# A change to a kernel

A Trainium2 kernel in Tile for eight cores. Each change is traced through the code before it is run; then its result is given, and at the end why.

## The reference

~~~python
import jax, jax.numpy as jnp
from jax import lax
import numpy as np
D_MODEL = 2048
BATCH = 1
SEQ = 256
DEPTH = 1
MIX_WIDTH = D_MODEL
POOL_WIDTH = D_MODEL // 2
POOL_WINDOWS = (2, 4, 8, 16)
N_POOL_GROUPS = len(POOL_WINDOWS)
POOL_GROUP_DIM = POOL_WIDTH // N_POOL_GROUPS
HGRN_WIDTH = MIX_WIDTH - POOL_WIDTH
HGRN_EXPAND = 128
HGRN_HEADS = HGRN_WIDTH // HGRN_EXPAND
HGRN_HEAD_I = HGRN_WIDTH // HGRN_HEADS
HGRN_QK = HGRN_HEADS * HGRN_EXPAND
IN_WIDTH = POOL_WIDTH + 2 * HGRN_QK + 2 * HGRN_WIDTH
CHUNK = 64
D_FF = 5632
N_MOD = 9
EPS = 1e-6
kernel_name = "hybrid_pool_hgrn2_macaron_adaln"
def rmsnorm(x, w):
    xf = x.astype(jnp.float32)
    y = xf * lax.rsqrt(jnp.mean(xf * xf, axis=-1, keepdims=True) + EPS)
    return (y * w.astype(jnp.float32)).astype(x.dtype)
def modulate(h, shift, scale):
    return h * (1.0 + scale[:, None, :]) + shift[:, None, :]
def swiglu(h, w_gate, w_up, w_down):
    return (jax.nn.silu(h @ w_gate) * (h @ w_up)) @ w_down
def causal_multiscale_pool(u):
    B, S, G, Cg = u.shape
    uf = u.astype(jnp.float32)
    wmax = max(POOL_WINDOWS)
    cs = jnp.cumsum(uf, axis=1)
    csp = jnp.pad(cs, ((0, 0), (wmax, 0), (0, 0), (0, 0)))
    t = jnp.arange(S)
    means = []
    for g, w in enumerate(POOL_WINDOWS):
        win = csp[:, wmax:, g] - csp[:, wmax - w:wmax - w + S, g]
        cnt = jnp.minimum(t + 1, w).astype(jnp.float32)
        means.append(win / cnt[None, :, None])
    mean = jnp.stack(means, axis=2)
    return (mean - uf).astype(u.dtype)
def hgrn2_chunk_scan(q, k, v, logf):
    B, S, H, Dk = q.shape
    Dv = v.shape[-1]
    N = S // CHUNK
    def to_chunks(a):
        return a.reshape(B, N, CHUNK, H, a.shape[-1]).transpose(1, 0, 3, 2, 4)
    qc, kc, vc, gc = to_chunks(q), to_chunks(k), to_chunks(v), to_chunks(logf)
    causal = jnp.tril(jnp.ones((CHUNK, CHUNK), dtype=bool))
    def step(s_prev, inp):
        qb, kb, vb, gb = inp
        b = jnp.cumsum(gb, axis=2)
        diff = b[:, :, :, None, :] - b[:, :, None, :, :]
        decay = jnp.exp(jnp.where(causal[:, :, None], diff, -jnp.inf))
        attn = jnp.einsum('bhtd,bhsd,bhtsd->bhts', qb, kb, decay)
        o = (jnp.einsum('bhts,bhsv->bhtv', attn, vb)
             + jnp.einsum('bhtd,bhdv->bhtv', qb * jnp.exp(b), s_prev))
        b_last = b[:, :, -1:, :]
        s_new = (jnp.exp(b_last[:, :, 0, :])[..., None] * s_prev
                 + jnp.einsum('bhsd,bhsv->bhdv', kb * jnp.exp(b_last - b), vb))
        return s_new, o
    s0 = jnp.zeros((B, H, Dk, Dv), jnp.float32)
    _, o = lax.scan(step, s0, (qc, kc, vc, gc))
    return o.transpose(1, 0, 3, 2, 4).reshape(B, S, H, Dv)
def setup_float32(seed: int = 0) -> dict:
    key = jax.random.key(0)
    ks = jax.random.split(key, 20)
    L, D = DEPTH, D_MODEL
    nrm = jax.random.normal
    return {
        "x": nrm(ks[0], (BATCH, SEQ, D), jnp.float32),
        "c": nrm(ks[1], (BATCH, D), jnp.float32),
        "w_ada": nrm(ks[2], (L, D, N_MOD * D), jnp.float32) * (0.5 * D ** -0.5),
        "b_ada": nrm(ks[3], (L, N_MOD * D), jnp.float32) * 0.01,
        "norm1_w": 1.0 + 0.02 * nrm(ks[4], (L, D), jnp.float32),
        "ffn1_gate": nrm(ks[5], (L, D, D_FF), jnp.float32) * D ** -0.5,
        "ffn1_up": nrm(ks[6], (L, D, D_FF), jnp.float32) * D ** -0.5,
        "ffn1_down": nrm(ks[7], (L, D_FF, D), jnp.float32) * D_FF ** -0.5,
        "norm2_w": 1.0 + 0.02 * nrm(ks[8], (L, D), jnp.float32),
        "w_in": nrm(ks[9], (L, D, IN_WIDTH), jnp.float32) * D ** -0.5,
        "pool_w": nrm(ks[10], (L, N_POOL_GROUPS, POOL_GROUP_DIM, POOL_GROUP_DIM), jnp.float32) * POOL_GROUP_DIM ** -0.5,
        "pool_scale": 1.0 + 0.1 * nrm(ks[11], (L, POOL_WIDTH), jnp.float32),
        "lb_logits": 0.1 * nrm(ks[12], (L + 1, HGRN_QK), jnp.float32),
        "gnorm_w": 1.0 + 0.02 * nrm(ks[13], (L, HGRN_HEAD_I), jnp.float32),
        "w_out": nrm(ks[14], (L, MIX_WIDTH, D), jnp.float32) * MIX_WIDTH ** -0.5,
        "norm3_w": 1.0 + 0.02 * nrm(ks[15], (L, D), jnp.float32),
        "ffn2_gate": nrm(ks[16], (L, D, D_FF), jnp.float32) * D ** -0.5,
        "ffn2_up": nrm(ks[17], (L, D, D_FF), jnp.float32) * D ** -0.5,
        "ffn2_down": nrm(ks[18], (L, D_FF, D), jnp.float32) * D_FF ** -0.5,
        "final_norm_w": 1.0 + 0.02 * nrm(ks[19], (D,), jnp.float32),
    }
def reference_float32(x, c, w_ada, b_ada, norm1_w, ffn1_gate, ffn1_up, ffn1_down, norm2_w, w_in,
              pool_w, pool_scale, lb_logits, gnorm_w, w_out, norm3_w, ffn2_gate, ffn2_up,
              ffn2_down, final_norm_w):
    B, S, _ = x.shape
    p = jax.nn.softmax(lb_logits.astype(jnp.float32), axis=0)
    lb_all = jnp.cumsum(p, axis=0) - p[0]
    c_act = jax.nn.silu(c)
    splits = [POOL_WIDTH, POOL_WIDTH + HGRN_QK, POOL_WIDTH + 2 * HGRN_QK,
              POOL_WIDTH + 2 * HGRN_QK + HGRN_WIDTH]
    for l in range(DEPTH):
        mod = c_act @ w_ada[l] + b_ada[l]
        sh1, sc1, g1, sh2, sc2, g2, sh3, sc3, g3 = jnp.split(mod, N_MOD, axis=-1)
        h = modulate(rmsnorm(x, norm1_w[l]), sh1, sc1)
        x = x + 0.5 * g1[:, None, :] * swiglu(h, ffn1_gate[l], ffn1_up[l], ffn1_down[l])
        h = modulate(rmsnorm(x, norm2_w[l]), sh2, sc2)
        z = h @ w_in[l]
        zp, zq, zf, zi, zg = jnp.split(z, splits, axis=-1)
        u = zp.reshape(B, S, N_POOL_GROUPS, POOL_GROUP_DIM)
        pooled = causal_multiscale_pool(u)
        y_pool = (jnp.einsum('bsgc,gcd->bsgd', pooled, pool_w[l]).reshape(B, S, POOL_WIDTH)
                  * pool_scale[l])
        lb = lb_all[l + 1]
        forget = lb + (1.0 - lb) * jax.nn.sigmoid(zf.astype(jnp.float32))
        qh = jax.nn.silu(zq.astype(jnp.float32)).reshape(B, S, HGRN_HEADS, HGRN_EXPAND)
        kh = (1.0 - forget).reshape(B, S, HGRN_HEADS, HGRN_EXPAND)
        gh = jnp.log(forget).reshape(B, S, HGRN_HEADS, HGRN_EXPAND)
        vh = zi.astype(jnp.float32).reshape(B, S, HGRN_HEADS, HGRN_HEAD_I)
        o = hgrn2_chunk_scan(qh, kh, vh, gh)
        o = rmsnorm(o, gnorm_w[l]) * jax.nn.silu(
            zg.astype(jnp.float32).reshape(B, S, HGRN_HEADS, HGRN_HEAD_I))
        y_hgrn = o.reshape(B, S, HGRN_WIDTH).astype(x.dtype)
        mix = jnp.concatenate([y_pool.astype(x.dtype), y_hgrn], axis=-1) @ w_out[l]
        x = x + g2[:, None, :] * mix
        h = modulate(rmsnorm(x, norm3_w[l]), sh3, sc3)
        x = x + 0.5 * g3[:, None, :] * swiglu(h, ffn2_gate[l], ffn2_up[l], ffn2_down[l])
    return rmsnorm(x, final_norm_w)
_drawn_inputs = setup_float32
def setup_float32(seed=0):
    import zlib
    import numpy as np
    out = dict(_drawn_inputs(seed))
    spreads = {}
    factors = {'b_ada': 5.355,
     'norm1_w': 8.0,
     'norm2_w': 8.0,
     'pool_scale': 9.099,
     'lb_logits': 8.0,
     'gnorm_w': 27.175,
     'norm3_w': 31.44,
     'final_norm_w': 25.599}
    for name, (base, spread) in spreads.items():
        noise = np.random.default_rng([zlib.crc32(name.encode()), seed]).standard_normal(out[name].shape)
        drawn = base * np.exp(spread * noise) if base else spread * noise
        out[name] = __import__('jax').numpy.asarray(drawn.astype(out[name].dtype))
    for name, factor in factors.items():
        out[name] = (out[name] * factor).astype(out[name].dtype)
    return out
def setup_inputs():
    return {k: jnp.asarray(v).astype(jnp.bfloat16) for k, v in setup_float32(0).items()}
def reference(**inputs):
    out = reference_float32(**{k: v.astype(jnp.float32) for k, v in inputs.items()})
    return jax.tree.map(lambda v: v.astype(jnp.bfloat16), out)
~~~

## The kernel

This version passes the check below. Parts that the changes do not touch are left out, as marked.

~~~python
from contextlib import ExitStack
import numpy as np
import ml_dtypes
import concourse.bass as bass
import concourse.tile as tile
from concourse import mybir
BF = mybir.dt.bfloat16
F32 = mybir.dt.float32
AF = mybir.ActivationFunctionType
OP = mybir.AluOpType
AX = mybir.AxisListType
G = [list(range(8))]
D = 2048
EPS = 1e-6
WINDOWS = (2, 4, 8, 16)
LO_LEVELS = (16, 8, 4, 2, 1)
# ... lines 17 to 35 left out
def _mask_table():
    p = np.arange(128) % 32
    t = np.arange(32)
    m = np.zeros((128, 6, 32), np.float32)
    for l, b in enumerate(LO_LEVELS):
# ... lines 41 to 53 stand in the diff
        if len(last) >= 3:
            tc.add_manual_dep(
                d.ins, last[-3].ins.name,
                mybir.DependencyInfo(mybir.DependencyClass.Sync, mybir.DependencyReason.DATA),
                reason="bulk loads stay few in flight")
        last.append(d)
        return d
    with tc.sbuf_pool(name="one", bufs=1) as one, tc.sbuf_pool(name="rot", bufs=2) as rot, \
            tc.sbuf_pool(name="ada", bufs=3) as adap, \
            tc.psum_pool(name="gu", bufs=6) as pgu, tc.psum_pool(name="mm", bufs=2) as pmm:
        def S(shape, dt, name):
            return one.tile(shape, dt, name=name)
        wbuf = S([128, 16 * 1408], BF, "wbuf")
        gu1 = gu2 = wbuf[:].rearrange("p (k f) -> p k f", k=16)
        wi = wbuf[:, 12288:].rearrange("p (k j f) -> p k j f", k=16, j=5)
        stage = ExitStack()
        cur = [stage.enter_context(tc.sbuf_pool(name="first", bufs=1))]
        def L(shape, dt, name):
            return cur[0].tile(shape, dt, name=name)
        def next_stage(name):
# ... lines 74 to 103 stand in the diff
        nc.vector.memset(onesf[:], 1.0)
        epsc = S([128, 1], F32, "epsc")
        nc.vector.memset(epsc[:], EPS)
        act = S([128, 6, 256], BF, "act")
# ... lines 108 to 110 left out
        xT = S([128, 2, 256], F32, "xT")
        send = [S([128, 8, 256], BF, f"send{c}") for c in range(2)]
        rb = [S([128, 8, 256], BF, f"rb{c}") for c in range(2)]
        ub = [S([128, 8, 256], BF, f"ub{c}") for c in range(2)]
        mrecv = S([128, 8, 4], F32, "mrecv")
        shrecv = [S([128, 8, 2], F32, f"shrecv{i}") for i in range(2)]
        ssrecv = [S([128, 8, 2], F32, f"ssrecv{i}") for i in range(3)]
        mod = S([128, 9, 2], F32, "mod")
        cols = S([128, 47], F32, "cols")
        cact = S([128, 16], BF, "cact")
# ... lines 121 to 127 stand in the diff
            for c in range(2):
                for k in range(16):
# ... lines 130 to 141 stand in the diff
        nc.vector.reciprocal(out=ce[:], in_=ce[:])
        nc.vector.tensor_mul(out=cact[:], in0=ce[:], in1=cols[:, 0:16])
# ... lines 144 to 176 stand in the diff
                load(wd[:, k, :], src[64 + 128 * k:192 + 128 * k, :])
            load(wd[64:128, 5, :], src[0:64, :])
        def coll(n, shared):
            return tc.collective(replica_groups=G, shared_outs=[s[:] for s in shared], sems=n)
        def gather(cc, i, out, in_, pat="R p f -> S p R f"):
            inc = cc.remote_dma_broadcast_einops(out[:], in_, remote_sem=cc.sems[i], repeat=pat)
            cc.wait_inc(cc.sems[i], inc, acquire=[out[:]])
        def a2a(cc, i, out, in_):
            inc = cc.remote_dma_broadcast_einops(out[:], in_[:], remote_sem=cc.sems[i], rearrange="R p S f -> S p R f")
            cc.wait_inc(cc.sems[i], inc, acquire=[out[:]])
        wo = S([128, 3, D], BF, "wo")
        pw = S([128, 256], BF, "pw")
        def ffn_gu(w, rhs, evac, order):
            tiles = [pgu.tile([128, 2, 256], F32, name="gu") for _ in range(6)]
            def mm(i, kt, st, sp):
# ... lines 192 to 229 left out
        def tok_rstd(recv, name):
            rc = S([128, 2], F32, name)
            nc.vector.tensor_reduce(out=rc[:], in_=recv[:].rearrange("p r t -> p t r"), axis=AX.X, op=OP.add)
            rstd(rc[:], rc[:], 1.0 / D)
            return rc
        identf = S([128, 128], F32, "identf")
        nc.vector.tensor_copy(out=identf[:], in_=ident[:])
        def bcast_rows(rc, name):
            ps = pmm.tile([128, 512], F32, name="mm")
            for T in range(2):
                dg = rot.tile([128, 128], F32, name="dg")
                nc.vector.tensor_scalar_mul(out=dg[:], in0=identf[:], scalar1=rc[:, T:T + 1])
                nc.tensor.matmul(ps[:, 128 * T:128 * T + 128], lhsT=onesf[:], rhs=dg[:], start=True, stop=True)
            o = S([128, 256], F32, name)
            nc.scalar.copy(out=o[:], in_=ps[:, 0:256])
            return o
        half_g = S([128, 2, 2], F32, "half_g")
        amul = S([128, 3, 2], F32, "amul")
        def down(c):
            for q in range(4):
                ps = pgu.tile([128, 2, 256], F32, name="gu")
                for h in range(2):
                    kt = 2 * (2 * q + h) + c
                    for k in range(6):
                        nc.tensor.matmul(ps[:, h, :], lhsT=wd[:, k, 128 * kt:128 * kt + 128], rhs=act[:, k, :],
                                         start=h == 0 and k == 0, stop=h == 1 and k == 5, skip_group_check=True)
                eng = nc.vector.tensor_copy if q % 2 == 0 else nc.scalar.copy
                eng(out=send[c][:, 2 * q:2 * q + 2, :], in_=ps[:])
        with coll(7, [mrecv, shrecv[0]] + rb + ub + [ssrecv[0]]) as cc:
# ... lines 259 to 269 stand in the diff
                nc.vector.tensor_scalar(out=xnT[:, kt, :], in0=xnT[:, kt, :], scalar1=mrecv[:, r_, c_:c_ + 1],
# ... lines 271 to 276 stand in the diff
                    held.append(ps)
                    return
                lo = i - 1 if i else 5
                nc.scalar.activation(out=sg1[0:64, i, :], in_=ps[64:128, 0, :], func=AF.Silu)
                nc.scalar.activation(out=sg1[64:128, lo, :], in_=ps[0:64, 0, :], func=AF.Silu)
                nc.vector.tensor_mul(out=act[:, i, :], in0=ps[:, 1, :], in1=sg1[:, i, :])
# ... lines 283 to 301 stand in the diff
            load(pw[:], ins["pool_w"][0].rearrange("g c d -> (g c) d")[bass.ds(pid * 128, 128), :])
            ada_mm(3, wa[2])
            pss = pmm.tile([128, 512], F32, name="mm")
# ... lines 305 to 314 left out
        def sh_cols(recv, name):
            t = S([128, 16], BF, name)
            nc.vector.tensor_copy(out=t[:], in_=recv[:].rearrange("p r c -> p (r c)"))
            return t
# ... lines 319 to 484 stand in the diff
        pl = L([128, 256], BF, "pl")
        nc.scalar.copy(out=pl[:], in_=pp[:, 0:256])
        py = pmm.tile([128, 2, 256], F32, name="mm")
        for h in range(2):
            nc.tensor.matmul(py[:, h, :], lhsT=pw[:, 128 * h:128 * h + 128], rhs=pl[:], start=h == 0, stop=h == 1,
                             skip_group_check=True)
        yp = L([128, 2, 256], BF, "yp")
        for h in range(2):
            nc.scalar.mul(out=yp[:, h, :], in_=py[:, h, :], mul=cols[:, 45 + h:46 + h])
        with coll(6, rb + ub + [ssrecv[1], shrecv[1]]) as cc:
            wa = [ada_load(5), ada_load(7), ada_load(6)]
# ... lines 496 to 504 stand in the diff
                    for k, y in enumerate((yp[:, 0, :], yp[:, 1, :], yh[:])):
                        for h in range(2):
                            kt = 2 * (2 * q + h) + c
                            nc.tensor.matmul(ps[:, h, :], lhsT=wo[:, k, 128 * kt:128 * kt + 128], rhs=y,
                                             start=h == 0 and k == 0, stop=h == 1 and k == 2, skip_group_check=True)
# ... lines 510 to 517 stand in the diff
                u = rot.tile([128, 256], BF, name="u")
                nc.vector.tensor_scalar_mul(out=u[:], in0=xT[:, c, :], scalar1=amul[:, 2, c:c + 1])
                gather(cc, 2 + c, ub[c], u[:])
# ... lines 521 to 524 left out
        psb3 = pmm.tile([128, 512], F32, name="mm")
# ... lines 526 to 532 left out
        rb3 = bcast_rows(rc3, "rb3")
        sg2 = L([128, 6, 256], BF, "sg")
        gmix = L([128, 256], F32, "gmix")
        def evac2(i, ps):
# ... lines 537 to 545 left out
            nc.scalar.activation(out=sg2[64:128, lo, :], in_=gf[0:64, 0, :], func=AF.Silu, bias=bg[0:64, :])
            nc.vector.scalar_tensor_tensor(out=act[:, i, :], in0=gf[:, 1, :], scalar=b3[:, 2 * i + 1:2 * i + 2],
                                           in1=sg2[:, i, :], op0=OP.add, op1=OP.mult)
# ... lines 549 to 557 stand in the diff
            for c in range(2):
                down(c)
                a2a(cc, c, rb[c], send[c])
            pss = pmm.tile([128, 512], F32, name="mm")
# ... lines 562 to 568 stand in the diff
                yt = rot.tile([128, 256], BF, name="yt")
                nc.vector.tensor_copy(out=yt[:], in_=pt[:])
                gather(cc, 2 + c, ub[c], yt[:])
                sumsq_mm(c, pss)
            send_ss(cc, 4, pss, ssrecv[2])
        rc4 = tok_rstd(ssrecv[2], "rc4")
        of = L([128, 2, 8, 2, 128], BF, "of")
# ... lines 576 to 582 stand in the diff
            nc.sync.dma_start(out=outs[0][0, 128 * T:128 * T + 128, :],
                              in_=of[:, T].rearrange("p r c d -> p (r c d)"))
        stage.close()
~~~

## The check

Each version is built for the chip and then run in the instruction-level simulator with its race detector on. The run must end, and the outputs must be finite and agree with the reference within bounds. A version can fail by a data race, a semaphore race, a deadlock, NaN or inf, wrong values, a read of memory that it has not written, or a refusal by the build. The simulator fills memory that was never written with NaN and refuses most reads of bytes that still belong to an earlier tile. Tile gives a tile its slot at its first write; tiles of one tag take their slots in the order in which the code first writes them, while other ready work may be reordered; a deadlock over slots is found when the kernel is built. The race detector takes semaphore waits and drains, with what follows from them, as order. Queue order serves between TensorE's matmuls and transposes, except in the row-tile case below; on another engine it does not order a compute instruction's write after an earlier compute instruction's read, whatever the distance. It also counts as data races, when nothing orders them, two engines on one PSUM bank and 32-partition quadrant, reads included; two matmuls from different row tiles of one tiling mode into one bank and quadrant; and two Pool instructions in which different Q7 cores both read or both write the same 16 partitions, the cores being counted from each operand's start partition. A wait on an engine's compute instruction covers its earlier compute instructions. Most reads of SBUF or PSUM bytes last written under another tensor's name are refused, padding included.

## Change 1, to the kernel above

~~~diff
--- before.py
+++ after.py
@@ -41,13 +41,44 @@
         same = (p[:, None] // (2 * b)) == (t[None, :] // (2 * b))
         m[:, l] = same & ((p[:, None] % (2 * b)) < b) & ((t[None, :] % (2 * b)) >= b)
     m[:, 5] = p[:, None] == t[None, :]
-    return m
+    return m.astype(ml_dtypes.bfloat16), (np.arange(128)[:, None] // 32 == np.arange(128)[None, :] // 32).astype(ml_dtypes.bfloat16)
+def _decay_table():
+    cols = []
+    def level(B):
+        q, k = [], []
+        for t in range(128):
+            base = t // (2 * B) * 2 * B
+            m = base + B - 1
+            v = np.zeros(128, np.float32)
+            if t > m:
+                v[m + 1:t + 1] = 1
+                q.append(v)
+            else:
+                v[t + 1:m + 1] = 1
+                k.append(v)
+        cols.extend(q + k)
+    for B in LO_LEVELS:
+        level(B)
+    for B in (64, 32):
+        level(B)
+    for t in range(128):
+        v = np.zeros(128, np.float32)
+        v[t + 1:] = 1
+        cols.append(v)
+    for t in range(128):
+        v = np.zeros(128, np.float32)
+        v[:t + 1] = 1
+        cols.append(v)
+    return np.stack(cols, 1).astype(ml_dtypes.bfloat16)
 def kernel(tc, ins, outs):
     nc = tc.nc
     pid = nc.partition_id()
     t_ident = nc.inline_tensor(np.eye(128, dtype=ml_dtypes.bfloat16), name="c_ident")
     t_pool = nc.inline_tensor(_pool_table(), name="c_pool")
-    t_mask = nc.inline_tensor(_mask_table(), name="c_mask")
+    masks = _mask_table()
+    t_mask = nc.inline_tensor(masks[0], name="c_mask")
+    t_bmask = nc.inline_tensor(masks[1], name="c_bmask")
+    t_decay = nc.inline_tensor(_decay_table(), name="c_decay")
     last = []
     def load(out, in_):
         d = nc.sync.dma_start(out=out, in_=in_)
@@ -74,30 +105,37 @@
             stage.close()
             cur[0] = stage.enter_context(tc.sbuf_pool(name=name, bufs=1, reuse_waits="tile"))
         ident = S([128, 128], BF, "ident")
-        sm = L([47, 128], BF, "sm")
-        nc.scalar.dma_start(out=ident[:], in_=t_ident[:, :])
-        nc.scalar.dma_start(out=sm[0:16, :], in_=ins["c"][0].rearrange("(a b) -> a b", b=128))
+        sma = L([36, 128], BF, "sma")
+        smb = L([11, 128], BF, "smb")
+        x_in = ins["x"][0]
+        xt = L([128, 2, D], BF, "xt")
+        for T in range(2):
+            load(xt[:, T, :], x_in[128 * T:128 * T + 128, :])
         own = lambda ap: ap[bass.ds(pid * 256, 256)].rearrange("(a b) -> a b", b=128)
         bada = ins["b_ada"][0].rearrange("(j f) -> j f", j=9)
+        nc.scalar.dma_start(out=sma[0:16, :], in_=ins["c"][0].rearrange("(a b) -> a b", b=128))
+        nc.scalar.dma_start(out=ident[:], in_=t_ident[:, :])
         for c in range(2):
-            nc.scalar.dma_start(out=sm[24 + 9 * c:33 + 9 * c, :], in_=bada[:, bass.ds(pid * 256 + 128 * c, 128)])
-        nc.scalar.dma_start(out=sm[16:18, :], in_=own(ins["norm1_w"][0]))
-        x_in = ins["x"][0]
-        xt = L([128, 2, D], BF, "xt")
-        for T in range(2):
-            load(xt[:, T, :], x_in[128 * T:128 * T + 128, :])
+            nc.scalar.dma_start(out=sma[16 + 9 * c:25 + 9 * c, :], in_=bada[:, bass.ds(pid * 256 + 128 * c, 128)])
+        nc.scalar.dma_start(out=sma[34:36, :], in_=own(ins["norm1_w"][0]))
+        mask = S([128, 6, 32], BF, "mask")
+        bmask = S([128, 128], BF, "bmask")
+        ptab = S([128, 2, 256], BF, "ptab")
+        decay = S([128, 1152], BF, "decay")
         xo = L([128, 2, 256], BF, "xo")
-        nc.scalar.dma_start(out=xo[:], in_=x_in[:, bass.ds(pid * 256, 256)].rearrange("(a p) d -> p a d", p=128))
-        nc.scalar.dma_start(out=sm[18:20, :], in_=own(ins["norm2_w"][0]))
-        nc.scalar.dma_start(out=sm[20:22, :], in_=own(ins["norm3_w"][0]))
-        nc.scalar.dma_start(out=sm[22:24, :], in_=own(ins["final_norm_w"]))
-        nc.scalar.dma_start(out=sm[42:43, :], in_=ins["gnorm_w"][:, :])
-        nc.scalar.dma_start(out=sm[43:45, :], in_=ins["lb_logits"][:, bass.ds(pid * 128, 128)])
-        nc.scalar.dma_start(out=sm[45:47, :], in_=ins["pool_scale"][0, bass.ds((pid // 2) * 256, 256)].rearrange("(a b) -> a b", b=128))
-        mask = S([128, 6, 32], F32, "mask")
-        nc.scalar.dma_start(out=mask[:], in_=t_mask[:, :, :])
-        ptab = S([128, 2, 256], BF, "ptab")
-        nc.scalar.dma_start(out=ptab[:], in_=t_pool[bass.ds(pid // 2, 1), :, :].rearrange("o (a p) t -> p (o a) t", p=128))
+        def late_smalls():
+            sy = nc.sync.dma_start
+            sy(out=xo[:], in_=x_in[:, bass.ds(pid * 256, 256)].rearrange("(a p) d -> p a d", p=128))
+            sy(out=smb[0:2, :], in_=own(ins["norm2_w"][0]))
+            sy(out=smb[2:4, :], in_=own(ins["norm3_w"][0]))
+            sy(out=smb[4:6, :], in_=own(ins["final_norm_w"]))
+            sy(out=smb[6:7, :], in_=ins["gnorm_w"][:, :])
+            sy(out=smb[7:9, :], in_=ins["lb_logits"][:, bass.ds(pid * 128, 128)])
+            sy(out=smb[9:11, :], in_=ins["pool_scale"][0, bass.ds((pid // 2) * 256, 256)].rearrange("(a b) -> a b", b=128))
+            sy(out=mask[:], in_=t_mask[:, :, :])
+            sy(out=bmask[:], in_=t_bmask[:, :])
+            sy(out=ptab[:], in_=t_pool[bass.ds(pid // 2, 1), :, :].rearrange("o (a p) t -> p (o a) t", p=128))
+            sy(out=decay[:], in_=t_decay[:, :])
         ones = S([128, 128], BF, "ones")
         nc.vector.memset(ones[:], 1.0)
         onesf = S([128, 128], F32, "onesf")
@@ -121,7 +159,9 @@
         w_ada = ins["w_ada"][0]
         def ada_load(j):
             w = adap.tile([128, 16, 256], BF, name="wada")
-            load(w[:], w_ada[:, bass.ds(pid * 256 + j * D, 256)].rearrange("(k p) f -> p k f", p=128))
+            src = w_ada[:, bass.ds(pid * 256 + j * D, 256)].rearrange("(k p) f -> p k f", p=128)
+            for h in range(2):
+                load(w[:, 8 * h:8 * h + 8, :], src[:, 8 * h:8 * h + 8, :])
             return w
         def ada_mm(j, w):
             ps = pmm.tile([128, 512], F32, name="mm")
@@ -130,12 +170,12 @@
                     nc.tensor.matmul(ps[:, c:c + 1], lhsT=w[:, k, 128 * c:128 * c + 128], rhs=cact[:, k:k + 1],
                                      start=k == 0, stop=k == 15)
             for c in range(2):
-                b = 24 + 9 * c + j
+                b = 16 + 9 * c + j
                 nc.vector.tensor_add(out=mod[:, j, c:c + 1], in0=ps[:, c:c + 1], in1=cols[:, b:b + 1])
         wa = [ada_load(1), ada_load(0)]
         pst = pmm.tile([128, 1024], BF, name="mm")
-        nc.tensor.transpose(pst[:, 0:47], sm[:], ident[0:47, 0:47])
-        nc.vector.tensor_copy(out=cols[:], in_=pst[:, 0:47])
+        nc.tensor.transpose(pst[:, 0:36], sma[:], ident[0:36, 0:36])
+        nc.vector.tensor_copy(out=cols[:, 0:36], in_=pst[:, 0:36])
         ce = L([128, 16], F32, "ce")
         nc.scalar.activation(out=ce[:], in_=cols[:, 0:16], func=AF.Exp, scale=-1.0)
         nc.vector.tensor_scalar_add(out=ce[:], in0=ce[:], scalar1=1.0)
@@ -144,33 +184,35 @@
         def rstd(out, ms, scale):
             nc.scalar.activation(out=out, in_=ms, func=AF.Ln, scale=scale, bias=epsc[:])
             nc.scalar.activation(out=out, in_=out, func=AF.Exp, scale=-0.5)
-        junk = L([128, D], BF, "junk")
+        def preload(func, after):
+            d = rot.tile([128, 1], F32, name="tbl")
+            p0 = 0 if after.shape[0] == 128 else 64
+            nc.scalar.activation(out=d[p0:p0 + after.shape[0], :], in_=after, func=func)
         ss0 = L([128, 2], F32, "ss0")
+        junk = L([128, 2, D], BF, "junk")
+        nc.scalar.activation(out=junk[:, 0, :], in_=xt[:, 0, :], func=AF.Square, accum_out=ss0[:, 0:1])
+        nc.vector.scalar_tensor_tensor(out=junk[:, 1, :], in0=xt[:, 1, :], scalar=1.0, in1=xt[:, 1, :],
+                                       op0=OP.mult, op1=OP.mult, accum_out=ss0[:, 1:2])
         xnT = L([128, 16, 256], BF, "xnT")
         for T in range(2):
-            nc.scalar.activation(out=junk[:], in_=xt[:, T, :], func=AF.Square, accum_out=ss0[:, T:T + 1])
             rstd(ss0[:, T:T + 1], ss0[:, T:T + 1], 1.0 / D)
             nc.vector.tensor_scalar_mul(out=xt[:, T, :], in0=xt[:, T, :], scalar1=ss0[:, T:T + 1])
         for q in range(4):
             ps = pgu.tile([128, 4, 256], BF, name="gu")
-            for k in range(4):
-                for T in range(2):
+            for T in range(2):
+                for k in range(4):
                     kt = 4 * q + k
                     nc.tensor.transpose(ps[:, k, 128 * T:128 * T + 128], xt[:, T, 128 * kt:128 * kt + 128], ident[:])
-            eng = nc.vector.tensor_copy if q % 2 == 0 else nc.scalar.copy
+            eng = nc.scalar.copy if q % 2 == 0 else nc.vector.tensor_copy
             eng(out=xnT[:, 4 * q:4 * q + 4, :], in_=ps[:])
-        pso = pgu.tile([128, 2, 256], BF, name="gu")
-        for c in range(2):
-            for T in range(2):
-                nc.tensor.transpose(pso[:, c, 128 * T:128 * T + 128], xo[:, T, 128 * c:128 * c + 128], ident[:])
-        nc.vector.tensor_copy(out=xT[:], in_=pso[:])
         def load_gu(w, gname, uname):
             for half in range(2):
                 for par in range(2):
-                    ks = slice(8 * half + par, 8 * half + par + 7, 2)
-                    for gi, nm in enumerate((gname, uname)):
-                        src = ins[nm][0].rearrange("(k p) f -> p k f", p=128)
-                        load(w[:, ks, 704 * gi:704 * gi + 704], src[:, ks, :])
+                    for e in range(2):
+                        ks = slice(8 * half + 4 * e + par, 8 * half + 4 * e + par + 3, 2)
+                        for gi, nm in enumerate((gname, uname)):
+                            src = ins[nm][0].rearrange("(k p) f -> p k f", p=128)
+                            load(w[:, ks, 704 * gi:704 * gi + 704], src[:, ks, :])
         def load_down(nm):
             src = ins[nm][0]
             for k in range(5):
@@ -259,11 +301,12 @@
             for j, w in zip((1, 0), wa):
                 ada_mm(j, w)
             msend = S([128, 4], F32, "msend")
-            nc.vector.scalar_tensor_tensor(out=msend[:, 0:2], in0=mod[:, 1, :], scalar=1.0, in1=cols[:, 16:18],
+            nc.vector.scalar_tensor_tensor(out=msend[:, 0:2], in0=mod[:, 1, :], scalar=1.0, in1=cols[:, 34:36],
                                            op0=OP.add, op1=OP.mult)
             nc.vector.tensor_copy(out=msend[:, 2:4], in_=mod[:, 0, :])
             gather(cc, 0, mrecv, msend[:])
             load_gu(gu1, "ffn1_gate", "ffn1_up")
+            late_smalls()
             load_down("ffn1_down")
             for kt in [0, 2, 4, 6, 1, 3, 5, 7, 8, 10, 12, 14, 9, 11, 13, 15]:
                 r_, c_ = kt // 2, kt % 2
@@ -271,6 +314,7 @@
                                         scalar2=mrecv[:, r_, 2 + c_:3 + c_], op0=OP.mult, op1=OP.add)
             sg1 = L([128, 6, 256], BF, "sg")
             held = []
+            preload(AF.Silu, xnT[:, 15, 0:1])
             def evac1(i, ps):
                 if i == 5:
                     nc.scalar.activation(out=sg1[64:128, 4, :], in_=ps[0:64, 0, :], func=AF.Silu)
@@ -283,19 +327,30 @@
                 if i == 0:
                     nc.vector.tensor_mul(out=act[64:128, 5, :], in0=held[0][64:128, 0, :], in1=sg1[64:128, 5, :])
             ffn_gu(gu1, lambda kt: xnT[:, kt, :], evac1, ORDER)
+            preload(AF.Exp, act[64:128, 5, 0:1])
+            pst2 = pmm.tile([128, 1024], BF, name="mm")
+            nc.tensor.transpose(pst2[:, 0:11], smb[:], ident[0:11, 0:11])
+            nc.vector.tensor_copy(out=cols[:, 36:47], in_=pst2[:, 0:11])
+            pso = pmm.tile([128, 2, 256], BF, name="mm")
+            for c in range(2):
+                for T in range(2):
+                    nc.tensor.transpose(pso[:, c, 128 * T:128 * T + 128], xo[:, T, 128 * c:128 * c + 128], ident[:])
+            nc.vector.tensor_copy(out=xT[:], in_=pso[:])
             wa = [ada_load(2), ada_load(4), ada_load(3)]
             ada_mm(2, wa[0])
             nc.vector.tensor_scalar_mul(out=half_g[:, 0, :], in0=mod[:, 2, :], scalar1=0.5)
             ada_mm(4, wa[1])
-            nc.vector.scalar_tensor_tensor(out=amul[:, 1, :], in0=mod[:, 4, :], scalar=1.0, in1=cols[:, 18:20],
+            nc.vector.scalar_tensor_tensor(out=amul[:, 1, :], in0=mod[:, 4, :], scalar=1.0, in1=cols[:, 36:38],
                                            op0=OP.add, op1=OP.mult)
             down(0)
             a2a(cc, 1, rb[0], send[0])
             down(1)
             a2a(cc, 2, rb[1], send[1])
             w_in = ins["w_in"][0]
-            for slot, j in enumerate((0, 3, 1, 2, 4)):
-                load(wi[:, :, slot, :], w_in[:, bass.ds(pid * 128 + j * 1024, 128)].rearrange("(k p) f -> p k f", p=128))
+            for h in range(2):
+                for slot, j in enumerate((0, 3, 2, 1, 4)):
+                    src = w_in[:, bass.ds(pid * 128 + j * 1024, 128)].rearrange("(k p) f -> p k f", p=128)
+                    load(wi[:, 8 * h:8 * h + 8, slot, :], src[:, 8 * h:8 * h + 8, :])
             w_out = ins["w_out"][0]
             load(wo[:, 0:2, :], w_out[bass.ds((pid // 2) * 256, 256), :].rearrange("(k p) f -> p k f", p=128))
             load(wo[:, 2, :], w_out[bass.ds(pid * 128 + 1024, 128), :])
@@ -319,166 +374,182 @@
         sh2 = sh_cols(shrecv[0], "sh2c")
         sh2b = L([128, 16, 128], BF, "sh2b")
         nc.vector.tensor_copy(out=sh2b[:], in_=sh2[:].unsqueeze(2).broadcast_to([128, 16, 128]))
-        bcm = L([128, 3], F32, "bcm")
+        bcm = L([128, 2], F32, "bcm")
         psb = pmm.tile([128, 512], F32, name="mm")
-        for i in range(3):
+        for i in range(2):
             for k in range(16):
-                nc.tensor.matmul(psb[:, i:i + 1], lhsT=wi[:, k, 2 + i, :], rhs=sh2[:, k:k + 1], start=k == 0, stop=k == 15)
-        nc.vector.tensor_copy(out=bcm[:], in_=psb[:, 0:3])
-        btm = L([128, 256], F32, "btm")
+                nc.tensor.matmul(psb[:, i:i + 1], lhsT=wi[:, k, 3 + i, :], rhs=sh2[:, k:k + 1], start=k == 0, stop=k == 15)
+        nc.vector.tensor_copy(out=bcm[:], in_=psb[:, 0:2])
+        btm = L([128, 384], F32, "btm")
         psb2 = pmm.tile([128, 512], F32, name="mm")
         for k in range(16):
-            nc.tensor.matmul(psb2[:, 0:256], lhsT=sh2b[:, k, :], rhs=wi[:, k, 0:2, :],
-                             start=k == 0, stop=k == 15)
-        nc.vector.tensor_copy(out=btm[:], in_=psb2[:, 0:256])
-        lbt = L([128, 4], F32, "lbt")
+            nc.tensor.matmul(psb2[:, 0:384], lhsT=sh2b[:, k, :], rhs=wi[:, k, 0:3, :], start=k == 0, stop=k == 15)
+        nc.vector.tensor_copy(out=btm[:], in_=psb2[:, 0:384])
+        nbc = L([128, 2], F32, "nbc")
+        nc.vector.tensor_scalar_mul(out=nbc[:], in0=bcm[:], scalar1=-1.0)
+        lbt = L([128, 2], F32, "lbt")
         nc.vector.tensor_sub(out=lbt[:, 0:1], in0=cols[:, 43:44], in1=cols[:, 44:45])
         nc.scalar.activation(out=lbt[:, 0:1], in_=lbt[:, 0:1], func=AF.Exp)
         nc.vector.tensor_scalar_add(out=lbt[:, 0:1], in0=lbt[:, 0:1], scalar1=1.0)
         nc.vector.reciprocal(out=lbt[:, 0:1], in_=lbt[:, 0:1])
         nc.vector.tensor_scalar_max(out=lbt[:, 0:1], in0=lbt[:, 0:1], scalar1=1e-18)
-        nc.vector.tensor_scalar(out=lbt[:, 1:2], in0=lbt[:, 0:1], scalar1=-1.0, scalar2=1.0, op0=OP.mult, op1=OP.add)
-        nbc = L([128, 3], F32, "nbc")
-        nc.vector.tensor_scalar_mul(out=nbc[:], in0=bcm[:], scalar1=-1.0)
-        zt = [pgu.tile([128, 2, 256], F32, name="gu") for _ in range(3)]
-        def zmm(i, kt, st, sp):
-            uk = ub[kt % 2][:, kt // 2, :]
-            if i == 0:
-                for T in range(2):
-                    nc.tensor.matmul(zt[0][:, T, :], lhsT=uk[:, 128 * T:128 * T + 128],
-                                     rhs=wi[:, kt, 0:2, :],
-                                     start=st and T == 0, stop=sp and T == 1, skip_group_check=True)
-            elif i == 1:
-                for h in range(2):
-                    nc.tensor.matmul(zt[1][:, h, :], lhsT=wi[:, kt, 2 + h, :], rhs=uk,
-                                     start=st and h == 0, stop=sp and h == 1, skip_group_check=True)
-            else:
-                nc.tensor.matmul(zt[2][:, 0, :], lhsT=wi[:, kt, 4, :], rhs=uk, start=st, stop=sp, skip_group_check=True)
-        for kt in range(0, 16, 2):
-            for i in range(3):
-                zmm(i, kt, kt == 0, False)
-        for i in (1, 0, 2):
-            for kt in range(1, 16, 2):
-                zmm(i, kt, False, kt == 15)
-        rc2 = tok_rstd(ssrecv[0], "rc2")
-        rb2 = bcast_rows(rc2, "rb2")
-        zf = L([128, 256], F32, "zf")
-        nc.vector.tensor_mul(out=zf[:], in0=zt[1][:, 1, :], in1=rb2[:])
-        zq = L([128, 256], F32, "zq")
-        nc.vector.tensor_mul(out=zq[:], in0=zt[1][:, 0, :], in1=rb2[:])
-        ef = L([128, 256], F32, "ef")
-        nc.scalar.activation(out=ef[:], in_=zf[:], func=AF.Exp, scale=-1.0, bias=nbc[:, 1:2])
-        nc.vector.tensor_scalar_add(out=ef[:], in0=ef[:], scalar1=1.0)
-        sf = L([128, 256], F32, "sf")
-        nc.vector.reciprocal(out=sf[:], in_=ef[:])
-        lf = L([128, 256], F32, "lf")
-        nc.scalar.activation(out=lf[:], in_=sf[:], func=AF.Ln, scale=lbt[:, 1:2], bias=lbt[:, 0:1])
-        onesr = L([128, 256], F32, "onesr")
-        nc.gpsimd.memset(onesr[:], 1.0)
-        bb = L([128, 256], F32, "bb")
-        nc.vector.tensor_tensor_scan(out=bb[:], data0=onesr[:], data1=lf[:], initial=0.0, op0=OP.mult, op1=OP.add)
-        nlb = L([128, 1], F32, "nlb")
-        nc.vector.tensor_scalar_mul(out=nlb[:], in0=lbt[:, 1:2], scalar1=-1.0)
-        kk = L([128, 256], BF, "kk")
-        nc.vector.tensor_scalar(out=kk[:], in0=sf[:], scalar1=nlb[:], scalar2=lbt[:, 1:2], op0=OP.mult, op1=OP.add)
-        def silu_exp(z, bcol, ncol, name):
-            e = L([128, 256], F32, name + "e")
-            nc.scalar.activation(out=e[:], in_=z[:], func=AF.Exp, scale=-1.0, bias=ncol)
-            nc.vector.tensor_scalar_add(out=e[:], in0=e[:], scalar1=1.0)
-            nc.vector.reciprocal(out=e[:], in_=e[:])
-            o = L([128, 256], BF, name)
-            nc.vector.scalar_tensor_tensor(out=o[:], in0=z[:], scalar=bcol, in1=e[:], op0=OP.add, op1=OP.mult)
-            return o
-        qq = silu_exp(zq, bcm[:, 0:1], nbc[:, 0:1], "qq")
-        zg = L([128, 256], F32, "zg")
-        nc.vector.tensor_mul(out=zg[:], in0=zt[2][:, 0, :], in1=rb2[:])
-        gg = silu_exp(zg, bcm[:, 2:3], nbc[:, 2:3], "gg")
-        zpi = L([128, 2, 256], BF, "zpi")
-        for T in range(2):
-            nc.vector.scalar_tensor_tensor(out=zpi[:, T, :], in0=zt[0][:, T, :], scalar=rc2[:, T:T + 1], in1=btm[:],
-                                           op0=OP.mult, op1=OP.add)
-        dq = L([128, 8, 128], F32, "dq")
-        dk = L([128, 8, 128], F32, "dk")
-        eq = L([128, 8, 128], BF, "eq")
-        ek = L([128, 8, 128], BF, "ek")
-        levels = (128, 64, 32) + LO_LEVELS
-        for l, B in enumerate(levels):
-            nj = 128 // B
-            bv = bb[:].rearrange("p (j h b) -> p j h b", h=2, b=B)
-            ref = bv[:, :, 0, B - 1:B].broadcast_to([128, nj, B])
-            dv = lambda t: t[:, l, :].rearrange("p (j b) -> p j b", b=B)
-            nc.vector.tensor_sub(out=dv(dq), in0=bv[:, :, 1, :], in1=ref)
-            nc.gpsimd.tensor_sub(out=dv(dk), in0=ref, in1=bv[:, :, 0, :])
-        for a, b in ((0, 4), (4, 8)):
-            nc.scalar.activation(out=eq[:, a:b, :], in_=dq[:, a:b, :], func=AF.Exp)
-            nc.scalar.activation(out=ek[:, a:b, :], in_=dk[:, a:b, :], func=AF.Exp)
-        yqh = L([128, 3, 128], BF, "yqh")
-        ykh = L([128, 3, 128], BF, "ykh")
+        dgl = L([128, 128], F32, "dgl")
+        nc.vector.tensor_scalar_mul(out=dgl[:], in0=identf[:], scalar1=lbt[:, 0:1])
+        psl = pmm.tile([128, 512], F32, name="mm")
+        nc.tensor.matmul(psl[:, 0:128], lhsT=onesf[:], rhs=dgl[:], start=True, stop=True)
+        lbb = L([128, 2, 128], F32, "lbb")
+        omb = L([128, 2, 128], F32, "omb")
+        for T in range(2):
+            nc.vector.tensor_copy(out=lbb[:, T, :], in_=psl[:, 0:128])
+            nc.vector.tensor_scalar(out=omb[:, T, :], in0=psl[:, 0:128], scalar1=-1.0, scalar2=1.0, op0=OP.mult, op1=OP.add)
         yql = L([128, 5, 256], BF, "yql")
         ykl = L([128, 5, 256], BF, "ykl")
         nc.gpsimd.memset(yql[:], 0.0)
         nc.gpsimd.memset(ykl[:], 0.0)
         AT = L([128, 2, 128], BF, "AT")
         nc.gpsimd.memset(AT[:], 0.0)
-        for l, B in enumerate(levels):
-            h = lambda t: t[:].rearrange("p (j h b) -> p j h b", h=2, b=B)
-            e = lambda t: t[:, l, :].rearrange("p (j b) -> p j b", b=B)
-            if l < 3:
-                nc.vector.tensor_mul(out=yqh[:, l, :].rearrange("p (j b) -> p j b", b=B), in0=h(qq)[:, :, 1, :], in1=e(eq))
-                nc.vector.tensor_mul(out=ykh[:, l, :].rearrange("p (j b) -> p j b", b=B), in0=h(kk)[:, :, 0, :], in1=e(ek))
+        zt = [pgu.tile([128, 512], F32, name="gu") for _ in range(3)]
+        def zmm(i, kt, st, sp):
+            uk = ub[kt % 2][:, kt // 2, :]
+            if i < 2:
+                nc.tensor.matmul(zt[i][:, 0:384], lhsT=uk[:, 128 * i:128 * i + 128], rhs=wi[:, kt, 0:3, :],
+                                 start=st, stop=sp, skip_group_check=True)
             else:
-                o = lambda t: t[:, l - 3, :].rearrange("p (j h b) -> p j h b", h=2, b=B)
-                nc.vector.tensor_mul(out=o(yql)[:, :, 1, :], in0=h(qq)[:, :, 1, :], in1=e(eq))
-                nc.vector.tensor_mul(out=o(ykl)[:, :, 0, :], in0=h(kk)[:, :, 0, :], in1=e(ek))
-        p0 = pgu.tile([128, 512], F32, name="gu")
-        nc.tensor.matmul(p0[:, 0:128], lhsT=ykh[:, 0, :], rhs=yqh[:, 0, :], start=True, stop=True)
-        p1 = pgu.tile([128, 2, 64], F32, name="gu")
-        for T in range(2):
-            nc.tensor.matmul(p1[0:64, T, :], lhsT=ykh[:, 1, 64 * T:64 * T + 64], rhs=yqh[:, 1, 64 * T:64 * T + 64],
-                             start=True, stop=True)
-        p2 = pgu.tile([128, 2, 32], F32, name="gu")
-        for j in range(4):
-            po = 64 * (j % 2)
-            nc.tensor.matmul(p2[po:po + 32, j // 2, :], lhsT=ykh[:, 2, 32 * j:32 * j + 32], rhs=yqh[:, 2, 32 * j:32 * j + 32],
-                             start=True, stop=True, tile_position=(0, po))
+                for h in range(2):
+                    nc.tensor.matmul(zt[2][:, 256 * h:256 * h + 256], lhsT=wi[:, kt, 3 + h, :], rhs=uk,
+                                     start=st and h == 0, stop=sp and h == 1, skip_group_check=True)
+        for kt in range(0, 16, 2):
+            for i in range(3):
+                zmm(i, kt, kt == 0, False)
+        rc2 = tok_rstd(ssrecv[0], "rc2")
+        for i in range(2):
+            for kt in range(1, 16, 2):
+                zmm(i, kt, False, kt == 15)
+        rb2 = bcast_rows(rc2, "rb2")
+        for kt in range(1, 16, 2):
+            zmm(2, kt, False, kt == 15)
+        zf = L([128, 2, 128], F32, "zf")
+        for T in range(2):
+            nc.vector.scalar_tensor_tensor(out=zf[:, T, :], in0=zt[T][:, 256:384], scalar=rc2[:, T:T + 1],
+                                           in1=btm[:, 256:384], op0=OP.mult, op1=OP.add)
+        sf = L([128, 2, 128], F32, "sf")
+        nc.scalar.activation(out=sf[:], in_=zf[:], func=AF.Exp, scale=-1.0)
+        nc.vector.tensor_scalar_add(out=sf[:], in0=sf[:], scalar1=1.0)
+        nc.vector.reciprocal(out=sf[:], in_=sf[:])
+        yf = L([128, 2, 128], F32, "yf")
+        nc.vector.tensor_mul(out=yf[:], in0=sf[:], in1=omb[:])
+        fl = L([128, 2, 128], F32, "fl")
+        nc.vector.tensor_add(out=fl[:], in0=yf[:], in1=lbb[:])
+        lf = L([128, 2, 128], BF, "lf")
+        nc.scalar.activation(out=lf[:], in_=fl[:], func=AF.Ln)
+        ktk = L([128, 2, 128], BF, "ktk")
+        nc.gpsimd.tensor_sub(out=ktk[:], in0=omb[:], in1=yf[:])
+        E = L([128, 2, 1024], BF, "E")
+        for h in range(2):
+            for T in range(2):
+                dps = pgu.tile([128, 512], F32, name="gu")
+                if h == 0:
+                    nc.tensor.matmul(dps[:], lhsT=lf[:, T, :], rhs=decay[:, 0:512], start=True, stop=True)
+                elif T == 0:
+                    nc.tensor.matmul(dps[:], lhsT=lf[:, T, :], rhs=decay[:, 512:1024], start=True, stop=True)
+                else:
+                    nc.tensor.matmul(dps[:, 0:384], lhsT=lf[:, T, :], rhs=decay[:, 512:896], start=True, stop=True)
+                    nc.tensor.matmul(dps[:, 384:512], lhsT=lf[:, T, :], rhs=decay[:, 1024:1152], start=True, stop=True)
+                nc.scalar.activation(out=E[:, T, 512 * h:512 * h + 512], in_=dps[:], func=AF.Exp)
+        pk = pmm.tile([128, 2, 256], BF, name="mm")
+        for T in range(2):
+            nc.tensor.transpose(pk[:, 0, 128 * T:128 * T + 128], ktk[:, T, :], ident[:])
+        kk = L([128, 256], BF, "kk")
+        nc.vector.tensor_copy(out=kk[:], in_=pk[:, 0, :])
+        def silu_exp(h, name):
+            z = L([128, 256], F32, name + "z")
+            nc.vector.tensor_mul(out=z[:], in0=zt[2][:, 256 * h:256 * h + 256], in1=rb2[:])
+            e = L([128, 256], F32, name + "e")
+            nc.scalar.activation(out=e[:], in_=z[:], func=AF.Exp, scale=-1.0, bias=nbc[:, h:h + 1])
+            nc.vector.tensor_scalar_add(out=e[:], in0=e[:], scalar1=1.0)
+            nc.vector.reciprocal(out=e[:], in_=e[:])
+            o = L([128, 256], BF, name)
+            nc.vector.scalar_tensor_tensor(out=o[:], in0=z[:], scalar=bcm[:, h:h + 1], in1=e[:], op0=OP.add, op1=OP.mult)
+            return o
+        qq = silu_exp(0, "qq")
+        yqh = L([128, 3, 128], BF, "yqh")
+        ykh = L([128, 3, 128], BF, "ykh")
+        def emul(l, B, isk, eng):
+            src = (kk if isk else qq)[:]
+            hb = 0 if isk else 1
+            if B == 128:
+                out = (ykh if isk else yqh)[:, 0, :]
+                eng(out=out, in0=src[:, 128 * hb:128 * hb + 128], in1=E[:, 0 if isk else 1, 896:1024])
+                return
+            off = 128 * l + (64 if isk else 0)
+            e = E[:, :, off:off + 64].rearrange("p t (j b) -> p t j b", b=B)
+            sv = src.rearrange("p (t j h b) -> p t j h b", t=2, h=2, b=B)[:, :, :, hb, :]
+            if l < 5:
+                out = (ykl if isk else yql)[:, l, :].rearrange("p (t j h b) -> p t j h b", t=2, h=2, b=B)[:, :, :, hb, :]
+            else:
+                out = (ykh if isk else yqh)[:, l - 4, :].rearrange("p (t j b) -> p t j b", t=2, b=B)
+            eng(out=out, in0=sv, in1=e)
+        for l, B in enumerate(LO_LEVELS + (64, 32, 128)):
+            emul(l, B, False, nc.vector.tensor_mul)
+            emul(l, B, True, nc.gpsimd.tensor_mul if l % 2 == 1 else nc.vector.tensor_mul)
         pd = pmm.tile([128, 2, 6, 32], F32, name="mm")
-        for l in range(6):
+        for l in (5, 0, 1, 2, 3, 4):
             for jj in range(8):
                 po = 32 * (jj % 4)
                 ts = slice(32 * jj, 32 * jj + 32)
                 lk = ykl[:, l, ts] if l < 5 else kk[:, ts]
                 rq = yql[:, l, ts] if l < 5 else qq[:, ts]
                 nc.tensor.matmul(pd[po:po + 32, jj // 4, l, :], lhsT=lk, rhs=rq, start=True, stop=True, tile_position=(0, po))
+        p2 = pgu.tile([128, 2, 32], F32, name="gu")
+        for j in range(4):
+            po = 64 * (j % 2)
+            nc.tensor.matmul(p2[po:po + 32, j // 2, :], lhsT=ykh[:, 2, 32 * j:32 * j + 32], rhs=yqh[:, 2, 32 * j:32 * j + 32],
+                             start=True, stop=True, tile_position=(0, po))
+        p1 = pgu.tile([128, 2, 64], F32, name="gu")
+        for T in range(2):
+            nc.tensor.matmul(p1[0:64, T, :], lhsT=ykh[:, 1, 64 * T:64 * T + 64], rhs=yqh[:, 1, 64 * T:64 * T + 64],
+                             start=True, stop=True)
+        p0 = pgu.tile([128, 512], F32, name="gu")
+        nc.tensor.matmul(p0[:, 0:128], lhsT=ykh[:, 0, :], rhs=yqh[:, 0, :], start=True, stop=True)
+        md = L([128, 2, 6, 32], BF, "md")
+        nc.vector.tensor_mul(out=md[:], in0=pd[:], in1=mask[:].unsqueeze(1).broadcast_to([128, 2, 6, 32]))
+        for po in (0, 64):
+            nc.scalar.copy(out=AT[po:po + 32, :, po + 32:po + 64], in_=p2[po:po + 32, :, :])
+        nc.scalar.copy(out=AT[0:64, :, 64:128], in_=p1[0:64, :, :])
         a01 = L([128, 128], BF, "a01")
         nc.scalar.copy(out=a01[:], in_=p0[:, 0:128])
-        nc.scalar.copy(out=AT[0:64, :, 64:128], in_=p1[0:64, :, :])
-        for po in (0, 64):
-            nc.scalar.copy(out=AT[po:po + 32, :, po + 32:po + 64], in_=p2[po:po + 32, :, :])
-        md = L([128, 2, 6, 32], F32, "md")
-        for T in range(2):
-            nc.vector.tensor_mul(out=md[:, T, :, :], in0=pd[:, T, :, :], in1=mask[:])
         mr = L([128, 2, 32], BF, "mr")
         with nc.allow_low_precision("scores are bf16 matmul operands"):
             nc.vector.tensor_reduce(out=mr[:], in_=md[:].rearrange("p a l t -> p a t l"), axis=AX.X, op=OP.add)
-        for g in range(4):
-            sl = slice(32 * g, 32 * g + 32)
-            nc.vector.tensor_copy(out=AT[sl, :, sl], in_=mr[sl, :, :])
+        ad = L([128, 2, 4, 32], BF, "ad")
+        nc.vector.tensor_mul(out=ad[:], in0=mr[:].unsqueeze(2).broadcast_to([128, 2, 4, 32]),
+                             in1=bmask[:].rearrange("p (g t) -> p g t", g=4).unsqueeze(1).broadcast_to([128, 2, 4, 32]))
+        zpi = L([128, 2, 256], BF, "zpi")
+        for T in range(2):
+            nc.vector.scalar_tensor_tensor(out=zpi[:, T, :], in0=zt[T][:, 0:256], scalar=rc2[:, T:T + 1], in1=btm[:, 0:256],
+                                           op0=OP.mult, op1=OP.add)
+        gg = silu_exp(1, "gg")
+        ggw = L([128, 256], BF, "ggw")
+        nc.vector.tensor_scalar_mul(out=ggw[:], in0=gg[:], scalar1=cols[:, 42:43])
         po_ = pgu.tile([128, 512], F32, name="gu")
         v = lambda T: zpi[:, T, 128:256]
-        nc.tensor.matmul(po_[:, 0:128], lhsT=v(0), rhs=AT[:, 0, :], start=True, stop=True)
+        adv = lambda T: ad[:, T].rearrange("p g t -> p (g t)")
+        nc.tensor.matmul(po_[:, 0:128], lhsT=v(0), rhs=AT[:, 0, :], start=True, stop=False)
+        nc.tensor.matmul(po_[:, 0:128], lhsT=v(0), rhs=adv(0), start=False, stop=True)
         nc.tensor.matmul(po_[:, 128:256], lhsT=v(0), rhs=a01[:], start=True, stop=False)
-        nc.tensor.matmul(po_[:, 128:256], lhsT=v(1), rhs=AT[:, 1, :], start=False, stop=True)
+        nc.tensor.matmul(po_[:, 128:256], lhsT=v(1), rhs=AT[:, 1, :], start=False, stop=False)
+        nc.tensor.matmul(po_[:, 128:256], lhsT=v(1), rhs=adv(1), start=False, stop=True)
         sqo = L([128, 256], BF, "sqo")
         nc.scalar.activation(out=sqo[:], in_=po_[:, 0:256], func=AF.Square)
+        og = L([128, 256], F32, "og")
+        nc.vector.tensor_mul(out=og[:], in0=po_[:, 0:256], in1=ggw[:])
         psn = pmm.tile([128, 512], F32, name="mm")
         nc.tensor.matmul(psn[:, 0:256], lhsT=ones[:], rhs=sqo[:], start=True, stop=True)
         ro = L([128, 256], F32, "ro")
         nc.scalar.activation(out=ro[:], in_=psn[:, 0:256], func=AF.Ln, scale=1.0 / 128, bias=epsc[:])
         nc.scalar.activation(out=ro[:], in_=ro[:], func=AF.Exp, scale=-0.5)
-        on = L([128, 256], F32, "on")
-        nc.vector.tensor_mul(out=on[:], in0=po_[:, 0:256], in1=ro[:])
         yh = L([128, 256], BF, "yh")
-        nc.vector.scalar_tensor_tensor(out=yh[:], in0=on[:], scalar=cols[:, 42:43], in1=gg[:], op0=OP.mult, op1=OP.mult)
+        nc.vector.tensor_mul(out=yh[:], in0=og[:], in1=ro[:])
         pp = pmm.tile([128, 512], F32, name="mm")
         nc.tensor.matmul(pp[:, 0:256], lhsT=zpi[:, 0, 0:128], rhs=ptab[:, 0, :], start=True, stop=False)
         nc.tensor.matmul(pp[:, 0:256], lhsT=zpi[:, 1, 0:128], rhs=ptab[:, 1, :], start=False, stop=True)
@@ -496,9 +567,11 @@
             load_gu(gu2, "ffn2_gate", "ffn2_up")
             ada_mm(5, wa[0])
             ada_mm(7, wa[1])
-            nc.vector.scalar_tensor_tensor(out=amul[:, 2, :], in0=mod[:, 7, :], scalar=1.0, in1=cols[:, 20:22],
+            nc.vector.scalar_tensor_tensor(out=amul[:, 2, :], in0=mod[:, 7, :], scalar=1.0, in1=cols[:, 38:40],
                                            op0=OP.add, op1=OP.mult)
             ada_mm(6, wa[2])
+            gather(cc, 5, shrecv[1], mod[:, 6, :])
+            sh3 = sh_cols(shrecv[1], "sh3c")
             for c in range(2):
                 for q in range(4):
                     ps = pgu.tile([128, 2, 256], F32, name="gu")
@@ -510,8 +583,6 @@
                     eng = nc.vector.tensor_copy if q % 2 == 0 else nc.scalar.copy
                     eng(out=send[c][:, 2 * q:2 * q + 2, :], in_=ps[:])
                 a2a(cc, c, rb[c], send[c])
-            gather(cc, 5, shrecv[1], mod[:, 6, :])
-            sh3 = sh_cols(shrecv[1], "sh3c")
             pss = pmm.tile([128, 512], F32, name="mm")
             for c in range(2):
                 reduce_slot(c, mod[:, 5, c:c + 1])
@@ -549,9 +620,11 @@
             if i == 0:
                 nc.vector.scalar_tensor_tensor(out=act[64:128, 5, :], in0=gmix[64:128, :], scalar=b3[64:128, 10:11],
                                                in1=sg2[64:128, 5, :], op0=OP.add, op1=OP.mult)
+        load_down("ffn2_down")
         wa8 = ada_load(8)
-        load_down("ffn2_down")
+        preload(AF.Silu, rb3[:, 0:1])
         ffn_gu(gu2, lambda kt: ub[kt % 2][:, kt // 2, :], evac2, ORDER)
+        preload(AF.Exp, act[64:128, 5, 0:1])
         ada_mm(8, wa8)
         nc.vector.tensor_scalar_mul(out=half_g[:, 1, :], in0=mod[:, 8, :], scalar1=0.5)
         with coll(5, rb + ub + [ssrecv[2]]) as cc:
@@ -562,7 +635,7 @@
             for c in range(2):
                 reduce_slot(c, half_g[:, 1, c:c + 1])
                 u = rot.tile([128, 256], BF, name="u")
-                nc.vector.tensor_scalar_mul(out=u[:], in0=xT[:, c, :], scalar1=cols[:, 22 + c:23 + c])
+                nc.vector.tensor_scalar_mul(out=u[:], in0=xT[:, c, :], scalar1=cols[:, 40 + c:41 + c])
                 pt = pgu.tile([128, 256], BF, name="gu")
                 for T in range(2):
                     nc.tensor.transpose(pt[:, 128 * T:128 * T + 128], u[:, 128 * T:128 * T + 128], ident[:])
@@ -576,7 +649,7 @@
         for T in range(2):
             for c in range(2):
                 src = ub[c][:].rearrange("p r (t d) -> p r t d", t=2)[:, :, T, :]
-                if c == 0:
+                if T + c < 2:
                     nc.vector.tensor_scalar_mul(out=of[:, T, :, c, :], in0=src, scalar1=rc4[:, T:T + 1])
                 else:
                     nc.scalar.mul(out=of[:, T, :, c, :], in_=src, mul=rc4[:, T:T + 1])
~~~

### Trace

1. Hunks, in order.
- Tables: `_mask_table` returns bf16 masks plus a [128,128] block mask. `_decay_table` gives 0/1 columns.
- Smalls: `sm` splits into `sma` [36,128] and `smb` [11,128]. `late_smalls` loads on sync.
- `ada_load` is halved and the bias index becomes 16+9c+j.
- `ss0` is split between ScalarE and VectorE, `junk` doubles, `preload` is new, `load_gu` is re-cut.
- After FFN1: `pst2` and `pso` in tag "mm", with w_in slots (0,3,2,1,4).
- Mixer: token-major forget gate, decay by matmul into `dps` (tag "gu"), `E`, `emul`, `ad`, `ggw`.
- Third collective: the gather on sem 5 moves ahead. Then down order, preloads, the `cols` 40 index and the `of` split.

2. Are all rows of `sma` and `smb` written before the transposes? `sma`: 0:16 c, 16:25 and 25:34 b_ada, 34:36 norm1, so 36 rows. `smb`: 0:2, 2:4, 4:6, 6:7, 7:9, 9:11, so 11 rows. `cols[:, 36:47]` then holds norm2 36:38, norm3 38:40, final 40:42, gnorm 42, lb 43:45, pool 45:47. Readers use 34:36, 36:38, 38:40, 40+c, 42, 43/44 and 45+h. For j=8, c=1, b is 33, the last b_ada row. All agree. The odd count 11 zeroes only the following half-word, by the PSUM page of the Trainium skill; nothing reads it.

3. `load_gu`: half=0, e=0, par=0 gives slice(0,3,2), k 0 and 2; e=1 gives 4 and 6; the last, half=1, e=1, par=1, gives 13 and 15. Every k is covered once. `ada_load` covers 0:8 and 8:16.

4. Sum of squares: ScalarE writes `junk[:,0]` and `ss0[:,0:1]`; VectorE writes `junk[:,1]` and `ss0[:,1:2]`. These are disjoint bytes. Does `accum_out` on the VectorE form add? The printed lines do not show the accumulator's operator; the Advanced Engine Details page mentions only a fused reduce. This stays as residual doubt. Input and output lie in SBUF and `ss0` is F32.

5. `preload`: xnT[:,15,0:1] has 128 rows, so p0=0; `act[64:128,5,0:1]` has 64, so d[64:128]. Each source is written before: xnT by the modulation, act rows 64:128 when i==0. Could `Exp` of an act value overflow? norm1_w is about 8, so silu(gate)*up can pass 88 in a sample of 64 features, and d can hold inf. No line reads `d`, so it cannot reach an output. The stated check asks for finite outputs.

6. Decay columns: seven levels of 64 q plus 64 k make 896, then 128 suffix and 128 prefix columns: 1152, matching `decay`. First level, B=16: t=16, m=15 gives v[16:17], which is b_16-b_15; t=0 as a key gives v[1:16]. For h=1, T=0, E 896:1024 is the suffix sum, used as `E[:, 0, 896:1024]` for keys of tile 0. For T=1 columns 384:512 come from 1024:1152, the prefix, used for queries of tile 1. Each dps bank is fully written: 512, or 384+128 fp32.

7. `emul`: l=0 off 0, e [t2, j4, b16]; l=4 off 512, j64, b1; l=5 off 640 into yqh[:,1]; l=6 off 768 into yqh[:,2]; l=7 into [:,0]. The three free dims fit three 3-D patterns. Keys take off+64. Odd l sends the key product to GpSimd, with every operand in SBUF, starting at partition 0: the same cores as the memset. Unwritten halves of ykl and yql are zero.

8. Projection slots: slot 0 pool, 1 zi, 2 zf, 3 zq, 4 zg. `btm` 256:384 is zf; bcm columns 0 and 1 are slots 3 and 4; zt[2] halves match. forget = omb*sf + lbb and k = omb - omb*sf, as in the reference. `psl` is ones times diag(lb), hence a row broadcast of lb. lf as bf16 shifts logs by a relative 2^-9; large sums decay to nothing, so the error stays modest.

9. PSUM accumulation. zt[0] and zt[1] start at kt=0 and stop at 15; zt[2] starts only on h==0, and h=1 finds clear bits and overwrites. po_ closes its first column group before the second starts in the bank. In `pd`, eight jj times six l write all 128 partitions and 384 columns; po selects column tiles while every K is 128, so no row tiles differ. Reads of p2 and p1 stay within written partitions.

10. Scores: AT holds only the 32- and 64-level off-diagonal blocks over zeros; `ad` copies mr to four blocks and bmask keeps p//32 == t//32. Summing both through matmuls gives the full triangle; a01 gives tile 0 to tile 1. og*ro with ggw equals the old product.

11. Slots. "gu" has six: zt0..2 and dps0..2 fill them. Does dps3 wait for zt0, last read at zpi after E? Slots come from a free pool, and dps0 is freed by its Exp, so dps3 can take that slot. p2, p1 and p0 then use the dps slots, and po_ follows. "mm" has two: pst2 and pso are evacuated by VectorE before the ada tiles need them; psb, psb2 and psl go likewise; pk is copied before pd is read.

12. Moved gather: `gather(cc, 5, shrecv[1], mod[:, 6, :])` follows `ada_mm(6, ...)`, which writes that source. sem 5 is used once, wait_inc acquires shrecv[1] before sh_cols, and all cores keep one order. This closes as a wait without a cycle.

13. Space: first stage gains about 4 KiB (junk); persistent gain is about 2.2 KiB (decay 2304, bmask 256, mask -384). The mixer stage drops dq, dk, eq, ek (12 KiB) and adds E at 4 KiB plus small tiles. Growth is small. `of`: T+c<2 sends three of four pieces to VectorE, the last to ScalarE, disjointly.

14. Weighing: no certain fault was found. The riskiest new access is dps3 beside the long-held zt tiles, closed by the `E` activation that frees dps0. Residual doubts are the accumulator operator and the overflow in the unread `tbl` tile. The forecast is a pass.

Verdict before the run: it passes the check (chance of passing: 70 in 100).

### Result

The version produced NaN or inf.

~~~text
concourse.bass_interp.WorkerFailure: Worker process crashed during simulation: 1 (exit code 1), 2 (exit code 1), 3 (exit code 1), 4 (exit code 1), 5 (exit code 1), 6 (exit code 1), 7 (exit code 1), 8 (exit code 1)
Worker 1 raised bass_rust.NonfiniteError: dt.bfloat16@act_142_set+99584:[[1536, 64], [1, 1]]_acted has 2 nonfinite elements, 3.125%
(The other workers' errors are in this exception's `raised`, and on stderr.)
~~~

## Trying a fix

Step 5 names this fault. The 64 rows at step 1536 are `act[64:128, 5, 0:1]` in `preload(AF.Exp, ...)`; "acted" is its result, with 2 nonfinite elements. A repair can bound the function's argument for both Exp preloads while keeping the table warm-up and its dependence on `after`.

~~~diff
--- before.py
+++ after.py
@@ -188,5 +188,5 @@
             d = rot.tile([128, 1], F32, name="tbl")
             p0 = 0 if after.shape[0] == 128 else 64
-            nc.scalar.activation(out=d[p0:p0 + after.shape[0], :], in_=after, func=func)
+            nc.scalar.activation(out=d[p0:p0 + after.shape[0], :], in_=after, func=func, scale=1e-6)
         ss0 = L([128, 2], F32, "ss0")
         junk = L([128, 2, D], BF, "junk")
~~~

With scale 1e-6, a source value would have to exceed about 88 million before Exp overflowed, so both Exp preloads stay finite, and the Silu ones are harmless. Tile shapes, dependences and slot counts do not change. Since no line reads `d`, no output changes. The remaining risk is a fault later in the mixer or third collective that the early stop hid, or the VectorE accumulator; most of that code traced cleanly. Chance of passing: 77 in 100.

The patched version passed the check.

The run confirms that bounding the Exp argument removes the failure, and that nothing else in change 1 fails the check; the patched version was not run on a chip. For the check it cures the fault: the Exp result is now finite. No order is added, and every `preload` with its read of `after` stays. The one edit also scales the Silu calls, which no run showed to need it. It gives up nothing of the change.

## Why change 1 failed

The rule that decides is that NaN or inf fails the run where an activation produces it, not only in an output: the check lists "NaN or inf" among the failures by itself, and the message objects to the activation's own result. An fp32 exponential overflows above about 88.7. Before the change no line took Exp of values from `act`, so these lines met no such overflow. The inf would lie unread in `d`.

On a chip. Only the checker objects to this; by the code and the pages no harm to the result on a chip follows (not run).

The trace in hindsight. Step 5 reached the fault and closed it wrongly. It saw that products can pass 88 and that `d` can hold inf, then dismissed this with "No line reads `d`" and "The stated check asks for finite outputs". The check also lists "NaN or inf" by itself, so showing that the inf cannot reach an output was not enough.

The step also left the size as a possibility. With `norm1_w` near 8 and `ffn1_gate` and `ffn1_up` scaled by D ** -0.5, an estimate of a few elements over 88 among 64 was within reach. Nor did it weigh the second Exp preload, after FFN2, where `norm3_w` is near 31 and overflow is likelier still; the single line in `preload` serves both.

Step 14 then ranked this as residual doubt and put the `dps` slots first. Neither those slots nor the accumulator doubt of step 4 was a fault: both sets of lines stand in the patched version, which passed. Step 1 calls the collective with the moved gather the third, but `coll(6, ...)` is the second of the three in the printed code. That slip does not affect the verdict.

To carry over. When a change adds a dummy activation to load a table early, check that the function stays finite on the actual range of the operand: under this checker an inf that the activation produces fails the run even in a tile that nothing reads.
